# A change to a kernel

A Trainium2 kernel in raw Bass. Each change is traced through the code before it is run; then its result is given, and at the end why.

## The inputs

From the reference program:

~~~python
D_MODEL = 1024
BATCH = 1
SEQ = 512
DEPTH = 1
CHUNK = 64
EPS = 1e-6
GMLP_BLOCK = 128
GMLP_GROUPS = 4
GMLP_GROUP_DIM = 128
GMLP_WIDTH = GMLP_GROUPS * GMLP_GROUP_DIM
HG_HEADS = 8
HG_DK = 128
HG_DV = D_MODEL // HG_HEADS
HG_WIDTH = HG_HEADS * HG_DK
HG_VWIDTH = HG_HEADS * HG_DV
N_BRANCH = 2
D_FF = 4 * D_MODEL
IN_SPLITS = (GMLP_WIDTH, GMLP_WIDTH, HG_WIDTH, HG_WIDTH, HG_VWIDTH, HG_VWIDTH, D_MODEL, D_MODEL)
IN_COLS = sum(IN_SPLITS)
DEPTH_2 = 2
N_EVEN = (DEPTH_2 + 1) // 2
N_ODD = DEPTH_2 // 2
D_FF_2 = 2816
N_MOD = 9
ATT_HEADS = 4
ATT_QK_DIM = 64
ATT_V_DIM = 2 * ATT_QK_DIM
QK_COLS = ATT_HEADS * 2 * ATT_QK_DIM
ATT_WIDTH = ATT_HEADS * ATT_V_DIM
Q_BLOCK = 128
POOL_WINDOWS = (2, 4, 8, 16)
POOL_GROUPS = len(POOL_WINDOWS)
POOL_WIDTH = D_MODEL // 2
POOL_GROUP_DIM = POOL_WIDTH // POOL_GROUPS
AB_IN_WIDTH = 2 * QK_COLS + ATT_WIDTH + POOL_WIDTH
MIX_WIDTH = ATT_WIDTH + POOL_WIDTH
CONV_WIDTH = D_MODEL
CONV_K = 3
_drawn_inputs = setup_inputs
def setup_inputs(seed=0):
    out = dict(first_inputs(seed))
    for name, value in second_inputs(seed + 1).items():
        if name != "x":
            out[name + "_2"] = value
    return out
def setup_inputs(seed=0):
    import zlib
    import numpy as np
    out = dict(_drawn_inputs(seed))
    spreads = {}
    factors = {'gmlp_ln_g': 2.988,
     'gmlp_ln_b': 7.623,
     'hg_norm_g': 2.676,
     'qk_norm_g_2': 8.0,
     'lambda_q1_2': 64.0,
     'lambda_k1_2': 200.0,
     'lambda_q2_2': 4.299,
     'lambda_k2_2': 2.82,
     'subln_g_2': 2.913}
    for name, (base, spread) in spreads.items():
        noise = np.random.default_rng([zlib.crc32(name.encode()), seed]).standard_normal(out[name].shape)
        drawn = base * np.exp(spread * noise) if base else spread * noise
        out[name] = __import__('jax').numpy.asarray(drawn.astype(out[name].dtype))
    for name, factor in factors.items():
        out[name] = (out[name] * factor).astype(out[name].dtype)
    return out
~~~

## The kernel

This version passes the check below. Parts that the changes do not touch are left out, as marked.

~~~python
from contextlib import ExitStack
import concourse.bass as bass
from concourse import mybir
F32 = mybir.dt.float32
F32R = mybir.dt.float32r
I32 = mybir.dt.int32
U8 = mybir.dt.uint8
ALU = mybir.AluOpType
ACT = mybir.ActivationFunctionType
AX = mybir.AxisListType
ds = bass.ds
P = 128
EPS = 1e-6
class Steps:
    def __init__(self, sem, names, reps=1, base=0):
        self.sem, self.names, self.base, self.per = sem, list(names), base, len(names)
        assert len(set(self.names)) == self.per
        self.end = base + reps * self.per
        self.place = {n: k for k, n in enumerate(self.names)}
        self.cursor = 0
    def one(self, name):
        assert self.names[self.cursor % self.per] == name, (name, self.names[self.cursor % self.per])
        self.cursor += 1
        return 1
    def after(self, name, i=0):
        k = self.base + self.place[name] + 1
        return k + i * self.per if isinstance(i, int) else i * self.per + k
    def before(self, i=0):
        return self.base + i * self.per if isinstance(i, int) else i * self.per + self.base
# ... lines 30 to 37 left out
):
    _, S, D = x.shape
    DK = D // P
    NT = S // P
    PAN = 2 * P
    UNIT = DK * PAN
    GW = gmlp_ln_g.shape[1]
# ... lines 45 to 47 left out
    PAIRS = D // PAN
    HALVES = [64, 32, 16, 8, 4, 2, 1]
    LV = len(HALVES)
    MODS = w_ada_2.shape[2] // P
    AQ = w_ada_2.shape[2] // FFG
    AC = AQ // P
# ... lines 54 to 57 left out
    U_HG = 0
    U_GM = U_HG + 4 * PAIRS
# ... lines 60 to 83 left out
    with ctx:
# ... lines 85 to 93 left out
        def sem(name):
            return ctx.enter_context(nc.semaphore(name))
# ... lines 96 to 101 left out
        sq = sb("sq", [P, 2, S], F32)
        stats = sb("stats", [P, 2, S], F32)
        ssq, rstd = stats[:, 0, :], stats[:, 1, :]
        nt = sb("nt", [P, 2, S], F32)
        ev = sb("ev", [P, 2, 2 * S], F32)
        hid = sb("hid", [P, 2 * S], F32)
        ones = sb("ones", [P, P], F32)
# ... lines 109 to 111 left out
        cols = sb("cols", [P, 112], F32)
# ... lines 113 to 118 left out
        eps_col = sb("eps_col", [P, 1], F32)
        one_col = sb("one_col", [P, 1], F32)
# ... lines 121 to 124 left out
        def ar(name, shape, dt, kb):
            return sb(name, shape, dt, arena + kb * KB)
        c_hi = ar("c_hi", [P, DK, S], F32R, 0)
        c_lo = ar("c_lo", [P, DK, S], F32R, 16)
# ... lines 129 to 137 left out
        dif_i = ar("dif_i", [P, P], I32, 22)
        gt_f = ar("gt_f", [P, P], F32, 23)
# ... lines 140 to 146 stand in the diff
        ql = ar("ql", [P, 2, 2 * S], F32, 64)
        kl = ar("kl", [P, 2, 2 * S], F32, 72)
        def level_scores(v):
            if v == LV:
                return pm[:, 0:2, :].rearrange("p b (t n) -> p (b t) n", n=P)
# ... lines 152 to 154 left out
        eq = per_head(de)
# ... lines 156 to 159 left out
        gv = ar("gv", [P, NT, GW], F32, 56)
# ... lines 161 to 176 left out
        po = ctx.enter_context(nc.psum_tensor("po", [P, 2, 2, S], F32))
        pm = ctx.enter_context(nc.psum_tensor("pm", [P, 4, S], F32))
# ... lines 179 to 181 left out
        out_taken = [sem("out_taken0"), sem("out_taken1")]
# ... lines 183 to 187 left out
        gm_landed = sem("gm_landed")
# ... lines 189 to 192 left out
        s_r_act, s_r_dve = sem("gates_act"), sem("gates_dve")
        s_h_act, s_h_dve, s_h_pe = sem("hg_act"), sem("hg_dve"), sem("hg_pe")
        s_g_act, s_g_dve, s_g_pe = sem("gm_act"), sem("gm_dve"), sem("gm_pe")
        s_m_act, s_m_dve = sem("mix_act"), sem("mix_dve")
        s_f_act, s_f_dve, s_f_pe, s_ada = sem("ff_act"), sem("ff_dve"), sem("ff_pe"), sem("ada_dve")
        s_mods = sem("mods")
        s_w_act, s_w_dve = sem("ffn_act"), sem("ffn_dve")
# ... lines 200 to 208 left out
        for n, name in enumerate(NORMS):
# ... lines 210 to 215 left out
            if split:
                names += ["t0"]
                for k in range(1, DK):
                    names += [f"t{k}", f"lo{k - 1}"]
                names += [f"lo{DK - 1}"]
            else:
                names += [f"x{k}" for k in range(DK)]
# ... lines 223 to 243 stand in the diff
                       + [f"n{t}" for t in range(NT)] + [f"g{t}" for t in range(NT)] + [f"b{t}" for t in range(NT)]
                       + [f"{n}{g}" for g in range(4) for n in ("mb", "mu", "dl")])
        gm_pe = Steps(s_g_pe, ["ws", "mix"])
        mix_act = Steps(s_m_act, ["mh"], reps=PAIRS)
        mix_dve = Steps(s_m_dve, ["m", "ml"], reps=PAIRS, base=1)
        ff_act = Steps(s_f_act, [f"hi{v}" for v in range(4)], reps=FFG)
        ff_dve = Steps(s_f_dve, [f"{n}{v}" for v in range(4) for n in ("hid", "lo")], reps=FFG, base=1)
# ... lines 251 to 259 left out
                    ffn_dve[l, j, g] = Steps(s_w_dve, ["lo"], reps=n // 2, base=bd)
# ... lines 261 to 268 left out
        for g, w in enumerate(WIN):
            steps = w.bit_length() - 1
# ... lines 271 to 296 left out
        out_dve = Steps(s_o_dve, [f"c{t}" for t in range(NT)])
        C_MIX, C_FFN, C_FINAL, C_NG, C_CONV, C_PS, C_C, C_SUB, C_HG, C_QG = 0, 8, 16, 24, 72, 96, 100, 108, 109, 110
        def norm_cols(name):
            plain = {"mix": C_MIX, "ffn": C_FFN, "final": C_FINAL}
            if name in plain:
# ... lines 302 to 309 stand in the diff
                  "11": U_FFN[1, 0, len(GROUPS) - 1] + GROUPS[-1], "12": U_CO}
        def taken(eng, un, banks=2):
            s = un % 2
            eng.wait_ge(out_taken[s], un - s + 2 + banks)
# ... lines 314 to 322 left out
        def _(sp):
# ... lines 324 to 340 left out
            def load(slot, free, src):
# ... lines 342 to 344 left out
                dst = w_raw[:, slot, 0:kc * PAN].rearrange("p (k n) -> p k n", k=kc)
# ... lines 346 to 438 left out
        def _(pe):
# ... lines 440 to 489 left out
            for k in range(DK):
# ... lines 491 to 494 left out
                for t in range(NT):
                    mm = pe.transpose(pm[:, k % 4, t * P:(t + 1) * P], x_in[:, t, k * P:(k + 1) * P], ident[:, :])
                mm.then_inc(s_pre_pe, pre_pe.one(f"x{k}"))
            norm_sum("mix")
            def sixteenth(slot, un, tokens, j):
# ... lines 500 to 502 left out
                if tokens:
                    o = po[:, slot, :, :].rearrange("p b (t n) -> p (b t) n", n=PAN)
                    t = j // 4
                    for k in range(2 * (j % 4), 2 * (j % 4) + 2):
# ... lines 507 to 510 left out
                        mm = pe.matmul(o[:, t, :], al, wh, start=False, stop=(k == DK - 1))
                else:
# ... lines 513 to 518 left out
                    mm = pe.matmul(o, wl, a_hi[:, k, :], start=False, stop=(k == DK - 1))
                if j % 8 == 7:
                    mm.then_inc(chunk_done, 1)
# ... lines 522 to 525 left out
            def pair(p, tokens):
                u0 = p * 4 + (U_HG + 4)
                def ahead(j0, j1):
                    for j in range(j0, j1):
                        m = j // 16
                        sixteenth(m % 2, u0 + m, m in tokens, j % 16)
# ... lines 532 to 539 stand in the diff
                            pe.wait_ge(s_h_dve, hg_dve.after(f"cp{LV if v < 4 else v - 4}", p))
                    out_v = level_scores(v)
                    for t in range(2 * NT):
                        if v == LV:
                            ks, qs = kk[:, t * P:(t + 1) * P], qq[:, t * P:(t + 1) * P]
                        else:
                            ks, qs = kl[:, v % 2, t * P:(t + 1) * P], ql[:, v % 2, t * P // 2:(t + 1) * P // 2]
                        mm = pe.matmul(out_v[:, t, :], ks, qs, start=True, stop=True)
                    mm.then_inc(s_h_pe, hg_pe.one(f"s{v}"))
                    ahead(AHEAD[n], AHEAD[n + 1])
                pe.wait_ge(s_h_dve, hg_dve.after("KD", p))
                for h in range(2):
                    for j in range(NT - 1):
                        n = (NT - 1 - j) * P
                        o = (0, 384, 640)[j]
                        dst = pm[:, 2 * h + (j > 0), (0, 0, 256)[j]:(0, 0, 256)[j] + n]
                        mm = pe.matmul(dst, kd[:, h, j * P:(j + 1) * P], eq[:, h, o:o + n], start=True, stop=True)
                    mm.then_inc(s_h_pe, hg_pe.one(f"x{h}"))
                ahead(AHEAD[LV + 1], AHEAD[LV + 2])
                pe.wait_ge(s_h_act, hg_act.after("sc1", p))
                pe.wait_ge(out_taken[1], p * 4 + (U_HG + 6))
                for h in range(2):
                    for i in range(NT):
                        dst = pm[:, h, i * P:(i + 1) * P]
                        mm = pe.matmul(dst, zi[:, i, h * P:(h + 1) * P], st[:, h * NT + i, :],
                                       start=True, stop=(i == 0))
                        for j in range(i):
                            o = (0, 384, 640)[j] + (i - 1 - j) * P
                            mm = pe.matmul(dst, zi[:, j, h * P:(h + 1) * P], sc[:, h, o:o + P],
                                           start=False, stop=(j == i - 1))
                mm.then_inc(s_h_pe, hg_pe.one("o"))
# ... lines 571 to 577 stand in the diff
                pair(p, (3,))
            pair(PAIRS - 1, (2, 3))
            pe.wait_ge(gm_landed, 4 * 16)
            pe.wait_ge(s_h_dve, hg_dve.end)
            for g in range(4):
                mm = pe.transpose(pm[:, 0, g * P:(g + 1) * P], gm_in[:, 0, g * P:(g + 1) * P], ident[:, :])
            mm.then_inc(s_g_pe, gm_pe.one("ws"))
            pe.wait_ge(s_g_dve, gm_dve.after(f"b{NT - 1}"))
            for g in range(4):
                for n in range(NT):
                    mm = pe.matmul(pm[:, g, n * P:(n + 1) * P], gv[:, n, g * P:(g + 1) * P], ws_t[:, g, :],
                                   start=True, stop=True)
            mm.then_inc(s_g_pe, gm_pe.one("mix"))
# ... lines 591 to 601 left out
            down(U_OUT, DK, lambda k: pe.wait_ge(s_m_dve, mix_dve.after("ml", k // 2)))
            norm_sum("ffn")
            with pe.Fori(0, FFG) as g:
# ... lines 605 to 611 left out
                for l in range(2):
                    for j in range(AC):
                        mm = pe.matmul(pm[:, 3, l * AC + j:l * AC + j + 1], ada_acc[:, l, j * P:(j + 1) * P],
# ... lines 615 to 664 left out
            for n, (h, i) in enumerate(TILES):
# ... lines 666 to 675 left out
                for j in range(i + 1):
                    mm = pe.matmul(po[:, 1, h % 2, i * P:(i + 1) * P], vv[:, j, h * P:(h + 1) * P],
# ... lines 678 to 693 left out
            for t in range(NT):
# ... lines 695 to 698 left out
                for k in range(DK):
                    mm = pe.transpose(pm[:, 2 * (t % 2) + k // 4, (k % 4) * P:(k % 4 + 1) * P],
# ... lines 701 to 703 left out
        def _(act):
            def done(un):
                act.wait_ge(chunk_done, at(un, 2, 2))
            def norm(name):
                na, nd = norm_act[name], norm_dve[name]
                for k in range(DK):
                    wait_x(act, name, k)
                    if k >= 2:
                        act.wait_ge(s_n_dve, nd.after(f"add{k - 2}"))
                    act.activation(sq[:, k % 2, :], xT[:, k, :], ACT.Square).then_inc(s_n_act, na.one(f"sq{k}"))
# ... lines 714 to 717 left out
                act.activation(rstd[:, :], rstd[:, :], ACT.Exp, scale=-0.5).then_inc(s_n_act, na.one("rstd"))
# ... lines 719 to 721 left out
                for k in range(DK):
                    act.wait_ge(s_n_dve, nd.after(f"t{k}"))
                    act.activation(a_hi[:, k, :], nt[:, k % 2, :], ACT.Identity, bias=shift[:, k:k + 1])\
                        .then_inc(s_n_act, na.one(f"hi{k}"))
            act.wait_ge(s_pre_dve, pre_dve.after("vec"))
# ... lines 727 to 732 stand in the diff
                if m == 3:
# ... lines 734 to 744 stand in the diff
                elif step == "l":
                    act.wait_ge(s_r_act, fr_act.after("e", p))
# ... lines 747 to 772 stand in the diff
                        for i in range(j + 1, NT):
                            o = (0, 384, 640)[j] + (i - 1 - j) * P
                            src = cum[:, h * S + i * P:h * S + (i + 1) * P]
                            dst = eq[:, h, o:o + P]
                            if i == j + 1:
                                ins = act.activation(dst, src, ACT.Exp)
                            else:
                                if i - j == 2:
                                    e = h * S + (j + 2) * P - 1
                                    between = cum[:, e:e + 1]
                                else:
                                    between = small[:, h:h + 1]
                                ins = act.activation(dst, src, ACT.Exp, bias=between)
# ... lines 786 to 826 stand in the diff
            pair(PAIRS - 1, False)
            act.dma_start(gm_in[:, 0, :].rearrange("p (g n) -> p g n", g=4),
# ... lines 829 to 840 stand in the diff
                .then_inc(s_g_act, gm_act.one("gu0"))
            act.wait_ge(s_g_act, gm_act.after("gv1"))
            act.activation(gu[:, 2:4, :].rearrange("p b n -> p (b n)"), sq[:, :, :].rearrange("p b n -> p (b n)"),
                           ACT.Gelu).then_inc(s_g_act, gm_act.one("gu1"))
# ... lines 845 to 848 left out
            act.activation(mv[:, :, 1], mv[:, :, 1], ACT.Ln, bias=eps_col[:, :]).then_inc(s_g_act, gm_act.one("ln"))
            act.wait_ge(s_g_act, gm_act.after("ln"))
            act.activation(mv[:, :, 1], mv[:, :, 1], ACT.Exp, scale=-0.5).then_inc(s_g_act, gm_act.one("rs"))
            for g in range(4):
                act.wait_ge(s_g_dve, gm_dve.after(f"mu{g}"))
                act.activation(d_hi[:, g, :], gy[:, g, :], ACT.Copy).then_inc(s_g_act, gm_act.one(f"d{g}"))
            with act.Fori(0, PAIRS) as i:
                u0 = i * 4 + U_MIX
                for v in range(2):
                    done(u0 + 2 * v)
                    act.activation(ev[:, v, :], po[:, 0, :, :].rearrange("p b n -> p (b n)"), ACT.Sigmoid)\
                        .then_inc(out_taken[0], 2)
                act.wait_ge(s_m_dve, mix_dve.after("m", i))
# ... lines 862 to 968 left out
        def _(dve):
            def done(un):
                dve.wait_ge(chunk_done, at(un, 2, 2))
# ... lines 972 to 981 left out
            def norm(name, added=True):
# ... lines 983 to 992 left out
                def t(k):
                    if k >= 2:
                        dve.wait_ge(s_n_dve, nd.after(f"lo{k - 2}"))
                    dve.scalar_tensor_tensor(nt[:, k % 2, :], xT[:, k, :], gain[:, k:k + 1], rstd[:, :],
                                             ALU.mult, ALU.mult).then_inc(s_n_dve, nd.one(f"t{k}"))
                def lo(k):
                    dve.wait_ge(s_n_act, na.after(f"hi{k}"))
                    dve.scalar_tensor_tensor(a_lo[:, k, :], nt[:, k % 2, :], shift[:, k:k + 1],
                                             a_hi[:, k, :].bitcast(F32), ALU.add, ALU.subtract)\
                        .then_inc(s_n_dve, nd.one(f"lo{k}"))
# ... lines 1003 to 1007 left out
            def residual(u0, gates=None, then=None):
                for v in range(4):
# ... lines 1010 to 1013 left out
                    dve.wait_ge(out_taken[s], u0 + v - s + 2)
                    for b in range(2):
                        c = 2 * v + b
                        if gates is None:
                            ins = dve.tensor_tensor(xT[:, c, :], po[:, s, b, :], xT[:, c, :], ALU.add)
                        else:
# ... lines 1020 to 1026 stand in the diff
            dve.memset(small[:, :], 0.0).then_inc(s_pre_dve, pre_dve.one("zero"))
            dve.wait_ge(s_pre_pe, pre_pe.after("vec"))
            dve.tensor_copy(cols[:, :], pm[:, 0, 0:112]).then_inc(s_pre_dve, pre_dve.one("vec"))
            for l in range(2):
                dve.wait_ge(s_pre_pe, pre_pe.after(f"b{l}"))
                dve.tensor_copy(b_cols[:, l, :], pm[:, 1 + l, 0:MODS]).then_inc(s_pre_dve, pre_dve.one(f"b{l}"))
            dve.wait_ge(s_pre_act, pre_act.after("ec"))
            dve.tensor_scalar(c_act[:, :], c_act[:, :], 1.0, None, ALU.add).then_inc(s_pre_dve, pre_dve.one("c1"))
            dve.wait_ge(s_pre_dve, pre_dve.after("c1"))
            dve.reciprocal(c_act[:, :], c_act[:, :]).then_inc(s_pre_dve, pre_dve.one("c2"))
            dve.wait_ge(s_pre_dve, pre_dve.after("c2"))
            dve.tensor_tensor(c_act[:, :], c_act[:, :], cols[:, C_C:C_C + DK], ALU.mult)\
                .then_inc(s_pre_dve, pre_dve.one("c3"))
            for k in range(DK):
                dve.wait_ge(s_pre_pe, pre_pe.after(f"x{k}"))
                dve.tensor_copy(xT[:, k, :], pm[:, k % 4, :]).then_inc(s_pre_dve, pre_dve.one(f"x{k}"))
            def halves(buf, h):
                return buf.rearrange("p (b n) -> p b n", n=2 * h)
# ... lines 1045 to 1048 left out
            for v in range(LV):
                h = HALVES[v]
                dve.scalar_tensor_tensor(level_mask[:, v, 0:P // 2].rearrange("p (b n) -> p b n", n=h),
                                         halves(xor_i[:, :], h)[:, :, h:2 * h], float(2 * h),
                                         halves(gt_f[:, :], h)[:, :, h:2 * h],
                                         ALU.is_lt, ALU.mult).then_inc(masks_ready, 1)
            dve.tensor_scalar(level_mask[:, LV, :], dif_i[:, :], 0.0, None, ALU.is_equal).then_inc(masks_ready, 1)
# ... lines 1056 to 1101 stand in the diff
                        dve.wait_ge(s_h_dve, hg_dve.after(f"cp{v - 1 if v else LV}", p))
                def keep(v):
                    if v == LV:
                        kept, mask, got = st[:, :, :], level_mask[:, v, :].unsqueeze(1), level_scores(v)
                        shape = [P, 2 * NT, P]
                    else:
                        h = HALVES[v]
                        kept = st[:, :, :].rearrange("p t (b n) -> p t b n", n=2 * h)[:, :, :, h:2 * h]
                        mask = level_mask[:, v, 0:P // 2].rearrange("p (b n) -> p b n", n=h).unsqueeze(1)
                        got = level_scores(v).rearrange("p t (b n) -> p t b n", n=h)
# ... lines 1112 to 1123 stand in the diff
                    dve.tensor_tensor(ql[:, v % 2, 0:S].rearrange("p (b n) -> p b n", n=h), e3[:, :, h:2 * h],
                                      halves(qq[:, :], h)[:, :, h:2 * h], ALU.mult)\
                        .then_inc(s_h_dve, hg_dve.one(f"Q{v}"))
                    scores_there(v - 1 if v else LV)
                    dve.tensor_tensor(halves(kl[:, v % 2, :], h)[:, :, 0:h], e3[:, :, 0:h],
# ... lines 1129 to 1134 stand in the diff
                    c3 = cum[:, h * S:h * S + 384].rearrange("p (t n) -> p t n", n=P)
                    dve.tensor_tensor(kd[:, h, :].rearrange("p (t n) -> p t n", n=P),
                                      c3[:, :, P - 1:P].to_broadcast([P, NT - 1, P]), c3, ALU.subtract)\
                        .then_inc(s_h_dve, hg_dve.one(f"kd{h}"))
                keep(LV - 1)
                dve.wait_ge(s_h_act, hg_act.after("ekd", p))
                q3 = qq[:, :].rearrange("p (h n) -> p h n", h=2)
                k3 = kk[:, :].rearrange("p (h n) -> p h n", h=2)
                for j in range(NT - 1):
                    o, n = (0, 384, 640)[j], (NT - 1 - j) * P
                    dve.tensor_tensor(eq[:, :, o:o + n], eq[:, :, o:o + n], q3[:, :, (j + 1) * P:S], ALU.mult)\
# ... lines 1146 to 1171 stand in the diff
            dve.wait_ge(s_g_act, gm_act.after("ws"))
            dve.memset(ws_t[64:128, :, 0:64], 0.0).then_inc(s_g_dve, gm_dve.one("wz"))
            for t in range(NT):
                dve.bn_stats(bn[:, t, :], gv[:, t, :]).then_inc(s_g_dve, gm_dve.one(f"bn{t}"))
# ... lines 1176 to 1179 left out
            for t in range(NT):
                dve.tensor_scalar(gv[:, t, :], gv[:, t, :], mv[:, t, 0:1], mv[:, t, 1:2], ALU.subtract, ALU.mult)\
                    .then_inc(s_g_dve, gm_dve.one(f"n{t}"))
# ... lines 1183 to 1193 stand in the diff
                bs = gm_in[:, 1, g * P:(g + 1) * P].unsqueeze(1).to_broadcast([P, NT, P])
                dve.tensor_tensor(gy[:, g, :].rearrange("p (t n) -> p t n", n=P),
                                  pm[:, g, :].rearrange("p (t n) -> p t n", n=P), bs, ALU.add)\
# ... lines 1197 to 1203 left out
            with dve.Fori(0, PAIRS) as i:
                u0 = i * 4 + U_MIX
                for v in range(2):
                    done(u0 + 2 * v + 1)
                    dve.wait_ge(out_taken[0], u0 + 2 * v + 4)
                    dst = hid[:, :] if v == 0 else ev[:, 1, :]
                    if v == 0:
                        dve.wait_ge(s_m_dve, mix_dve.before(i))
                    dve.tensor_tensor(dst, ev[:, v, :], po[:, 1, :, :].rearrange("p b n -> p (b n)"), ALU.mult)\
                        .then_inc(out_taken[1], 2)
                dve.wait_ge(out_taken[1], u0 + 6)
                dve.tensor_tensor(hid[:, :], hid[:, :], ev[:, 1, :], ALU.add).then_inc(s_m_dve, mix_dve.one("m"))
# ... lines 1216 to 1447 left out
~~~

## The check

Each version is built for the chip and then run in the instruction-level simulator with its race detector on. The run must end, and the outputs must be finite and agree with the reference within bounds. A version can fail by a data race, a semaphore race, a deadlock, NaN or inf, wrong values, a read of memory that it has not written, or a refusal by the build. The simulator fills memory that was never written with NaN and refuses most reads of bytes that still belong to an earlier tile. The race detector takes semaphore waits and drains, with what follows from them, as order. Queue order serves between TensorE's matmuls and transposes, except in the row-tile case below; on another engine it does not order a compute instruction's write after an earlier compute instruction's read, whatever the distance. It also counts as data races, when nothing orders them, two engines on one PSUM bank and 32-partition quadrant, reads included; two matmuls from different row tiles of one tiling mode into one bank and quadrant; and two Pool instructions in which different Q7 cores both read or both write the same 16 partitions, the cores being counted from each operand's start partition. A wait on an engine's compute instruction covers its earlier compute instructions. Most reads of SBUF or PSUM bytes last written under another tensor's name are refused, padding included.

## Change 1, to the kernel above

~~~diff
--- before.py
+++ after.py
@@ -140,7 +140,7 @@
         cum = ar("cum", [P, 2 * S], F32, 32)
         kk = ar("kk", [P, 2 * S], F32, 36)
         qq = ar("qq", [P, 2 * S], F32, 40)
-        so = ar("so", [P, 2 * S], F32, 44)
+        zo = ar("zo", [P, 2 * S], F32, 44)
         st = ar("st", [P, 2 * NT, P], F32, 48)
         zi = ar("zi", [P, NT, PAN], F32, 52)
         de = ar("de", [P, 2, 2 * S], F32, 56)
@@ -223,21 +223,19 @@
             norm_dve[name] = Steps(s_n_dve, names, base=bd)
             bd = norm_dve[name].end
             norm_pe[name] = Steps(s_n_pe, ["sum"], base=n)
-        fr_act = Steps(s_r_act, ["e", "l", "eq", "k", "eo"], reps=PAIRS)
+        fr_act = Steps(s_r_act, ["e", "l", "eq", "lq", "rq", "k", "qc", "E0"], reps=PAIRS)
         fr_dve = Steps(s_r_dve, ["a", "lf", "t"] + [f"cum{j}" for j in range(2 * NT)]
-                       + ["q1", "q2", "q3", "T12", "st", "s1", "s2", "s3"], reps=PAIRS)
-        hg_act = Steps(s_h_act, [f"E{v}" for v in range(LV)]
+                       + ["T12", "st", "Dr0", "Dl0"], reps=PAIRS)
+        hg_act = Steps(s_h_act, ["E1", "eo", "E2", "E3", "lo", "E4", "ro", "E5", "E6"]
                        + [f"x{h}{j}{i}" for h in range(2) for j in range(NT - 1) for i in range(j + 1, NT)]
                        + ["ekd", "sc0", "sc1", "sqo", "lno", "rso", "yh"], reps=PAIRS)
         lv_names = []
         for v in range(LV):
-            if v == 0:
-                lv_names += ["Dr0", "Dl0"]
             if v + 1 < LV:
                 lv_names += [f"Dr{v + 1}", f"Dl{v + 1}"]
-            lv_names += [f"Q{v}", f"K{v}", f"cp{v - 1 if v else LV}"]
+            lv_names += [f"Q{v}", f"K{v}", f"cp{v - 1 if v else LV}"] + (["so"] if v == LV - 2 else [])
         hg_dve = Steps(s_h_dve, lv_names + ["kd0", "kd1", f"cp{LV - 1}", "QQ0", "QQ1", "QQ2", "KD", "y1", "y2", "yl"],
-                       reps=PAIRS)
+                       reps=PAIRS, base=1)
         hg_pe = Steps(s_h_pe, [f"s{v}" for v in [LV] + list(range(LV))] + ["x0", "x1", "o", "ss"], reps=PAIRS)
         gm_act = Steps(s_g_act, ["gv0", "gv1", "gu0", "gu1", "ws", "ln", "rs"] + [f"d{g}" for g in range(4)])
         gm_dve = Steps(s_g_dve, ["wz"] + [f"bn{t}" for t in range(NT)] + [f"ag{t}" for t in range(NT)]
@@ -302,8 +300,7 @@
                 return cols[:, plain[name]:plain[name] + DK], zero8[:, :]
             l, j = int(name[0]), int(name[1])
             return mgain[:, 3 * l + j, :], mod[:, l, 3 * j * DK:(3 * j + 1) * DK]
-        AHEAD = [9, 14, 19, 24, 29, 34, 39, 44, 49, 53, 60]
-        EVACS = [2, 5]
+        AHEAD = [8, 12, 17, 22, 27, 32, 37, 42, 51, 55, 59]
         x_unit = {"ffn": U_OUT, "final": U_FF + 8 * FFG - 4,
                   "01": U_FFN[0, 0, len(GROUPS) - 1] + GROUPS[-1], "02": U_ABO,
                   "10": U_FFN[0, 1, len(GROUPS) - 1] + GROUPS[-1],
@@ -532,8 +529,8 @@
                 ahead(0, AHEAD[0])
                 for n, v in enumerate([LV] + list(range(LV))):
                     if v == LV:
-                        pe.wait_ge(s_r_act, fr_act.after("k", p))
-                        pe.wait_ge(s_r_dve, fr_dve.after("s3", p))
+                        pe.wait_ge(s_h_dve, hg_dve.before(p))
+                        pe.wait_ge(s_r_act, fr_act.after("qc", p))
                     else:
                         pe.wait_ge(s_h_dve, hg_dve.after(f"K{v}", p))
                         if v >= 2:
@@ -571,7 +568,7 @@
                 ahead(AHEAD[LV + 2], AHEAD[LV + 3])
                 pe.wait_ge(s_h_act, hg_act.after("sqo", p))
                 for h in range(2):
-                    mm = pe.matmul(pm[:, 2 + h, :], ones[:, :], de[:, 0, h * S:(h + 1) * S], start=True, stop=True)
+                    mm = pe.matmul(pm[:, 2 + h, :], ones[:, :], kl[:, 1, h * S:(h + 1) * S], start=True, stop=True)
                 mm.then_inc(s_h_pe, hg_pe.one("ss"))
                 ahead(AHEAD[LV + 3], 64)
             with pe.Fori(0, PAIRS - 1) as p:
@@ -727,6 +724,8 @@
             act.activation(c_act[:, :], cols[:, C_C:C_C + DK], ACT.Exp, scale=-1.0)\
                 .then_inc(s_pre_act, pre_act.one("ec"))
             norm("mix")
+            def flat(buf):
+                return buf.rearrange("p b n -> p (b n)")
             def evac(m, p):
                 s = m % 2
                 done(p * 4 + (U_HG + m))
@@ -734,11 +733,9 @@
                     act.activation(zi[:, :, :], po[:, s, :, :].rearrange("p b (t n) -> p (b t) n", n=PAN), ACT.Copy)\
                         .then_inc(out_taken[s], 2)
                 else:
-                    dst = (ev[:, 0, :], sq[:, :, :].rearrange("p b n -> p (b n)"),
-                           stats[:, :, :].rearrange("p b n -> p (b n)"))[m]
-                    act.activation(dst, po[:, s, :, :].rearrange("p b n -> p (b n)"), ACT.Copy)\
+                    act.activation((ev[:, 0, :], flat(sq[:, :, :]), zo[:, :])[m], flat(po[:, s, :, :]), ACT.Copy)\
                         .then_inc(out_taken[s], 2)
-            def gates(p, step):
+            def gate_step(p, step):
                 if step == "e":
                     act.wait_ge(s_r_dve, fr_dve.after("a", p))
                     act.activation(ev[:, 1, :], ev[:, 1, :], ACT.Exp).then_inc(s_r_act, fr_act.one("e"))
@@ -747,26 +744,65 @@
                     act.activation(hid[:, :], ev[:, 1, :], ACT.Ln, bias=one_col[:, :])\
                         .then_inc(s_r_act, fr_act.one("l"))
                 elif step == "eq":
-                    act.wait_ge(out_taken[1], p * 4 + (U_HG + 4))
-                    act.activation(qq[:, :], sq[:, :, :].rearrange("p b n -> p (b n)"), ACT.Exp, scale=-1.0)\
+                    done(p * 4 + (U_HG + 1))
+                    act.activation(flat(sq[:, :, :]), flat(po[:, 1, :, :]), ACT.Exp, scale=-1.0)\
                         .then_inc(s_r_act, fr_act.one("eq"))
+                elif step == "lq":
+                    act.wait_ge(s_r_act, fr_act.after("eq", p))
+                    act.activation(flat(sq[:, :, :]), flat(sq[:, :, :]), ACT.Ln, bias=one_col[:, :])\
+                        .then_inc(s_r_act, fr_act.one("lq"))
+                elif step == "rq":
+                    act.wait_ge(s_r_act, fr_act.after("lq", p))
+                    act.activation(flat(sq[:, :, :]), flat(sq[:, :, :]), ACT.Exp, scale=-1.0)\
+                        .then_inc(s_r_act, fr_act.one("rq"))
                 elif step == "k":
                     act.wait_ge(s_r_dve, fr_dve.after("t", p))
                     act.activation(kk[:, :], ev[:, 0, :], ACT.Exp).then_inc(s_r_act, fr_act.one("k"))
+                elif step == "qc":
+                    act.wait_ge(out_taken[1], p * 4 + (U_HG + 4))
+                    act.activation(qq[:, :], flat(sq[:, :, :]), ACT.Copy).then_inc(s_r_act, fr_act.one("qc"))
                 else:
+                    act.wait_ge(s_r_dve, fr_dve.after("Dl0", p))
+                    act.activation(de[:, 0, :], de[:, 0, :], ACT.Exp).then_inc(s_r_act, fr_act.one("E0"))
+            def output_gate_step(p, step):
+                if step == "eo":
                     act.wait_ge(out_taken[0], p * 4 + (U_HG + 6))
-                    act.activation(so[:, :], stats[:, :, :].rearrange("p b n -> p (b n)"), ACT.Exp, scale=-1.0)\
-                        .then_inc(s_r_act, fr_act.one("eo"))
+                    act.activation(flat(stats[:, :, :]), zo[:, :], ACT.Exp, scale=-1.0)\
+                        .then_inc(s_h_act, hg_act.one("eo"))
+                elif step == "lo":
+                    act.wait_ge(s_h_act, hg_act.after("eo", p))
+                    act.activation(flat(stats[:, :, :]), flat(stats[:, :, :]), ACT.Ln, bias=one_col[:, :])\
+                        .then_inc(s_h_act, hg_act.one("lo"))
+                else:
+                    act.wait_ge(s_h_act, hg_act.after("lo", p))
+                    act.activation(flat(stats[:, :, :]), flat(stats[:, :, :]), ACT.Exp, scale=-1.0)\
+                        .then_inc(s_h_act, hg_act.one("ro"))
             def pair(p, more):
-                for v in range(LV):
+                for v in range(1, LV):
                     act.wait_ge(s_h_dve, hg_dve.after(f"Dl{v}", p))
                     act.activation(de[:, v % 2, :], de[:, v % 2, :], ACT.Exp).then_inc(s_h_act, hg_act.one(f"E{v}"))
-                    if v == EVACS[0]:
+                    if v == 1:
+                        output_gate_step(p, "eo")
+                    elif v == 2:
                         act.wait_ge(s_r_act, fr_act.after("k", p))
                         evac(0, p + 1)
-                    if v == EVACS[1]:
-                        act.wait_ge(s_r_dve, fr_dve.after("q3", p))
-                        evac(1, p + 1)
+                    elif v == 3:
+                        if more:
+                            gate_step(p + 1, "e")
+                        output_gate_step(p, "lo")
+                    elif v == 4:
+                        if more:
+                            gate_step(p + 1, "l")
+                        output_gate_step(p, "ro")
+                    elif v == 5:
+                        act.wait_ge(s_r_act, fr_act.after("qc", p))
+                        if more:
+                            gate_step(p + 1, "eq")
+                        else:
+                            evac(1, p + 1)
+                    elif more:
+                        gate_step(p + 1, "lq")
+                        gate_step(p + 1, "rq")
                 act.wait_ge(s_h_dve, hg_dve.after(f"K{LV - 1}", p))
                 for h in range(2):
                     for j in range(NT - 1):
@@ -786,41 +822,33 @@
                             ins.then_inc(s_h_act, hg_act.one(f"x{h}{j}{i}"))
                 act.wait_ge(s_h_dve, hg_dve.after("kd1", p))
                 act.activation(kd, kd, ACT.Exp).then_inc(s_h_act, hg_act.one("ekd"))
-                if more:
-                    gates(p + 1, "e")
                 for h in range(2):
                     act.wait_ge(s_h_pe, hg_pe.after(f"x{h}", p))
                     act.activation(sc[:, h, :].rearrange("p (b n) -> p b n", b=2), pm[:, 2 * h:2 * h + 2, 0:384],
                                    ACT.Copy).then_inc(s_h_act, hg_act.one(f"sc{h}"))
+                act.wait_ge(s_h_dve, hg_dve.after("KD", p))
                 if more:
-                    gates(p + 1, "l")
-                    gates(p + 1, "eq")
-                act.wait_ge(s_r_dve, fr_dve.after("s3", p))
+                    gate_step(p + 1, "k")
+                    gate_step(p + 1, "qc")
                 evac(2, p + 1)
                 act.wait_ge(s_h_pe, hg_pe.after("o", p))
-                act.activation(de[:, 0, :], pm[:, 0:2, :].rearrange("p b n -> p (b n)"), ACT.Square)\
-                    .then_inc(s_h_act, hg_act.one("sqo"))
+                act.activation(kl[:, 1, :], flat(pm[:, 0:2, :]), ACT.Square).then_inc(s_h_act, hg_act.one("sqo"))
+                act.wait_ge(s_h_pe, hg_pe.after("ss", p))
+                act.activation(kl[:, 1, :], flat(pm[:, 2:4, :]), ACT.Ln, bias=eps_col[:, :], scale=1.0 / P)\
+                    .then_inc(s_h_act, hg_act.one("lno"))
+                act.wait_ge(s_h_act, hg_act.after("lno", p))
+                act.activation(kl[:, 1, :], kl[:, 1, :], ACT.Exp, scale=-0.5).then_inc(s_h_act, hg_act.one("rso"))
                 if more:
-                    gates(p + 1, "k")
-                act.wait_ge(s_h_pe, hg_pe.after("ss", p))
-                act.activation(de[:, 1, :], pm[:, 2:4, :].rearrange("p b n -> p (b n)"), ACT.Ln,
-                               bias=eps_col[:, :], scale=1.0 / P).then_inc(s_h_act, hg_act.one("lno"))
-                act.wait_ge(s_h_act, hg_act.after("lno", p))
-                act.activation(de[:, 1, :], de[:, 1, :], ACT.Exp, scale=-0.5).then_inc(s_h_act, hg_act.one("rso"))
+                    gate_step(p + 1, "E0")
                 act.wait_ge(s_h_dve, hg_dve.after("y2", p))
-                act.activation(c_hi[:, ds(p * 2, 2), :].rearrange("p b n -> p (b n)"), de[:, 0, :], ACT.Copy)\
+                act.activation(flat(c_hi[:, ds(p * 2, 2), :]), hid[:, :], ACT.Copy)\
                     .then_inc(s_h_act, hg_act.one("yh"))
-                if more:
-                    gates(p + 1, "eo")
                 evac(3, p + 1)
             evac(0, 0)
-            gates(0, "e")
-            gates(0, "l")
-            evac(1, 0)
-            gates(0, "eq")
-            gates(0, "k")
+            for step in ("e", "l", "eq", "lq", "rq", "k", "qc"):
+                gate_step(0, step)
             evac(2, 0)
-            gates(0, "eo")
+            gate_step(0, "E0")
             evac(3, 0)
             with act.Fori(0, PAIRS - 1) as p:
                 pair(p, True)
@@ -829,12 +857,12 @@
                           gmlp_ws[0].rearrange("g q p -> q g p")).then_inc(gm_landed, 16)
             act.dma_start(gm_in[:, 1, :],
                           gmlp_bs.rearrange("a g n -> a (g n)").to_broadcast([P, 512])).then_inc(gm_landed, 16)
-            act.dma_start(hid[:, 0:512], gmlp_ln_g.to_broadcast([P, 512])).then_inc(gm_landed, 16)
-            act.dma_start(hid[:, 512:1024], gmlp_ln_b.to_broadcast([P, 512])).then_inc(gm_landed, 16)
+            act.dma_start(ev[:, 1, 0:512], gmlp_ln_g.to_broadcast([P, 512])).then_inc(gm_landed, 16)
+            act.dma_start(ev[:, 1, 512:1024], gmlp_ln_b.to_broadcast([P, 512])).then_inc(gm_landed, 16)
             act.wait_ge(s_h_dve, hg_dve.end)
-            for t in (0, 1):
-                taken(act, U_GM + 2 + t)
-            act.activation(gv[:, :, 0:PAN], stats[:, :, :].rearrange("p b (t n) -> p (b t) n", n=PAN), ACT.Gelu)\
+            for v in range(4):
+                taken(act, U_GM + v)
+            act.activation(gv[:, :, 0:PAN], zo[:, :].rearrange("p (t n) -> p t n", n=PAN), ACT.Gelu)\
                 .then_inc(s_g_act, gm_act.one("gv0"))
             act.activation(gv[:, :, PAN:2 * PAN], zi[:, :, :], ACT.Gelu).then_inc(s_g_act, gm_act.one("gv1"))
             act.activation(gu[:, 0:2, :].rearrange("p b n -> p (b n)"), ev[:, 0, :], ACT.Gelu)\
@@ -1020,7 +1048,7 @@
                             ins = dve.scalar_tensor_tensor(xT[:, c, :], po[:, s, b, :], gates[:, c:c + 1],
                                                            xT[:, c, :], ALU.mult, ALU.add)
                         ins.then_inc(out_taken[s], 1)
-            for s in (s_m_dve, s_f_dve, s_w_dve, s_ada, s_f_pe):
+            for s in (s_h_dve, s_m_dve, s_f_dve, s_w_dve, s_ada, s_f_pe):
                 dve.sem_inc(s, 1)
             for s in range(2):
                 dve.sem_inc(out_taken[s], 2)
@@ -1056,46 +1084,44 @@
             dve.memset(kl[:, :, :], 0.0).then_inc(masks_ready, 1)
             norm("mix", added=False)
             dve.wait_ge(masks_ready, LV + 4)
-            def gates(p):
-                dve.wait_ge(out_taken[0], p * 4 + (U_HG + 4))
-                dve.scalar_tensor_tensor(ev[:, 1, :], ev[:, 0, :], -1.0, ev[:, 0, :], ALU.mult, ALU.min)\
-                    .then_inc(s_r_dve, fr_dve.one("a"))
+            def flat(buf):
+                return buf.rearrange("p b n -> p (b n)")
+            def decay(p, step):
+                if step == "a":
+                    dve.wait_ge(out_taken[0], p * 4 + (U_HG + 4))
+                    dve.scalar_tensor_tensor(ev[:, 1, :], ev[:, 0, :], -1.0, ev[:, 0, :], ALU.mult, ALU.min)\
+                        .then_inc(s_r_dve, fr_dve.one("a"))
+                    return
                 dve.wait_ge(s_r_act, fr_act.after("l", p))
                 dve.scalar_tensor_tensor(ev[:, 1, :], ev[:, 0, :], 0.0, hid[:, :], ALU.min, ALU.subtract)\
                     .then_inc(s_r_dve, fr_dve.one("lf"))
                 dve.wait_ge(s_r_dve, fr_dve.after("lf", p))
                 dve.tensor_tensor(ev[:, 0, :], ev[:, 1, :], ev[:, 0, :], ALU.subtract)\
                     .then_inc(s_r_dve, fr_dve.one("t"))
+            def query(p):
+                dve.wait_ge(s_r_act, fr_act.after("rq", p))
+                dve.tensor_tensor(flat(sq[:, :, :]), flat(sq[:, :, :]), flat(po[:, 1, :, :]), ALU.mult)\
+                    .then_inc(out_taken[1], 2)
+            def sums(p):
                 for j in range(2 * NT):
                     dve.tensor_tensor_scan(cum[:, j * P:(j + 1) * P], ones[:, :], ev[:, 1, j * P:(j + 1) * P], 0.0,
                                            ALU.mult, ALU.add).then_inc(s_r_dve, fr_dve.one(f"cum{j}"))
-                silu(p, qq, sq, "q", "eq")
                 cv3 = cum[:, :].rearrange("p (h n) -> p h n", h=2)
                 dve.wait_ge(s_r_dve, fr_dve.after(f"cum{2 * NT - 1}", p))
                 dve.tensor_tensor(small[:, 0:2].unsqueeze(2), cv3[:, :, 2 * P - 1:2 * P], cv3[:, :, 3 * P - 1:3 * P],
                                   ALU.add).then_inc(s_r_dve, fr_dve.one("T12"))
-            def silu(p, buf, z, a, e):
-                dve.wait_ge(s_r_act, fr_act.after(e, p))
-                dve.tensor_scalar(buf[:, :], buf[:, :], 1.0, None, ALU.add).then_inc(s_r_dve, fr_dve.one(f"{a}1"))
-                dve.wait_ge(s_r_dve, fr_dve.after(f"{a}1", p))
-                dve.reciprocal(buf[:, :], buf[:, :]).then_inc(s_r_dve, fr_dve.one(f"{a}2"))
-                dve.wait_ge(s_r_dve, fr_dve.after(f"{a}2", p))
-                dve.tensor_tensor(buf[:, :], buf[:, :], z[:, :, :].rearrange("p b n -> p (b n)"), ALU.mult)\
-                    .then_inc(s_r_dve, fr_dve.one(f"{a}3"))
             def clear_scores():
                 dve.memset(st[:, :, :], 0.0).then_inc(s_r_dve, fr_dve.one("st"))
+            def exponents(v, semaphore, steps):
+                h = HALVES[v]
+                c3, d3 = halves(cum[:, :], h), halves(de[:, v % 2, :], h)
+                n = 2 * S // (2 * h)
+                mid = c3[:, :, h - 1:h].to_broadcast([P, n, h])
+                dve.tensor_tensor(d3[:, :, h:2 * h], c3[:, :, h:2 * h], mid, ALU.subtract)\
+                    .then_inc(semaphore, steps.one(f"Dr{v}"))
+                dve.tensor_tensor(d3[:, :, 0:h], mid, c3[:, :, 0:h], ALU.subtract)\
+                    .then_inc(semaphore, steps.one(f"Dl{v}"))
             def pair(p, more):
-                def exponents(v):
-                    h = HALVES[v]
-                    if v >= 2:
-                        dve.wait_ge(s_h_dve, hg_dve.after(f"K{v - 2}", p))
-                    c3, d3 = halves(cum[:, :], h), halves(de[:, v % 2, :], h)
-                    n = 2 * S // (2 * h)
-                    mid = c3[:, :, h - 1:h].to_broadcast([P, n, h])
-                    dve.tensor_tensor(d3[:, :, h:2 * h], c3[:, :, h:2 * h], mid, ALU.subtract)\
-                        .then_inc(s_h_dve, hg_dve.one(f"Dr{v}"))
-                    dve.tensor_tensor(d3[:, :, 0:h], mid, c3[:, :, 0:h], ALU.subtract)\
-                        .then_inc(s_h_dve, hg_dve.one(f"Dl{v}"))
                 def scores_there(v):
                     dve.wait_ge(s_h_pe, hg_pe.after(f"s{v}", p))
                     if v < LV:
@@ -1112,12 +1138,15 @@
                         shape = [P, 2 * NT, P // (2 * h), h]
                     dve.copy_predicated(kept, mask.to_broadcast(shape), got).then_inc(s_h_dve, hg_dve.one(f"cp{v}"))
                 for v in range(LV):
+                    if v + 1 < LV:
+                        if v >= 1:
+                            dve.wait_ge(s_h_dve, hg_dve.after(f"K{v - 1}", p))
+                        exponents(v + 1, s_h_dve, hg_dve)
+                    h = HALVES[v]
                     if v == 0:
-                        exponents(0)
-                    if v + 1 < LV:
-                        exponents(v + 1)
-                    h = HALVES[v]
-                    dve.wait_ge(s_h_act, hg_act.after(f"E{v}", p))
+                        dve.wait_ge(s_r_act, fr_act.after("E0", p))
+                    else:
+                        dve.wait_ge(s_h_act, hg_act.after(f"E{v}", p))
                     if v >= 2:
                         dve.wait_ge(s_h_pe, hg_pe.after(f"s{v - 2}", p))
                     e3 = halves(de[:, v % 2, :], h)
@@ -1129,6 +1158,16 @@
                                       halves(kk[:, :], h)[:, :, 0:h], ALU.mult)\
                         .then_inc(s_h_dve, hg_dve.one(f"K{v}"))
                     keep(v - 1 if v else LV)
+                    if v == 2 and more:
+                        decay(p + 1, "a")
+                    if v == 4 and more:
+                        decay(p + 1, "lf")
+                    if v == LV - 2:
+                        dve.wait_ge(s_h_act, hg_act.after("ro", p))
+                        dve.tensor_tensor(flat(stats[:, :, :]), flat(stats[:, :, :]), zo[:, :], ALU.mult)\
+                            .then_inc(s_h_dve, hg_dve.one("so"))
+                if more:
+                    query(p + 1)
                 for h in range(2):
                     if h:
                         scores_there(LV - 1)
@@ -1146,26 +1185,26 @@
                         .then_inc(s_h_dve, hg_dve.one(f"QQ{j}"))
                 dve.tensor_tensor(kd, kd, k3[:, :, 0:384], ALU.mult).then_inc(s_h_dve, hg_dve.one("KD"))
                 if more:
-                    gates(p + 1)
+                    sums(p + 1)
                     dve.wait_ge(s_h_pe, hg_pe.after("o", p))
                     clear_scores()
+                    exponents(0, s_r_dve, fr_dve)
                 dve.wait_ge(s_h_act, hg_act.after("rso", p))
-                dve.scalar_tensor_tensor(de[:, 0, :], pm[:, 0:2, :].rearrange("p b n -> p (b n)"),
-                                         cols[:, C_HG:C_HG + 1], de[:, 1, :], ALU.mult, ALU.mult)\
-                    .then_inc(s_h_dve, hg_dve.one("y1"))
+                dve.scalar_tensor_tensor(hid[:, :], flat(pm[:, 0:2, :]), cols[:, C_HG:C_HG + 1], kl[:, 1, :],
+                                         ALU.mult, ALU.mult).then_inc(s_h_dve, hg_dve.one("y1"))
                 dve.wait_ge(s_h_dve, hg_dve.after("y1", p))
-                dve.wait_ge(s_r_dve, fr_dve.after("s3", p))
-                dve.tensor_tensor(de[:, 0, :], de[:, 0, :], so[:, :], ALU.mult)\
+                dve.tensor_tensor(hid[:, :], hid[:, :], flat(stats[:, :, :]), ALU.mult)\
                     .then_inc(s_h_dve, hg_dve.one("y2"))
                 dve.wait_ge(s_h_act, hg_act.after("yh", p))
-                dve.tensor_tensor(c_lo[:, ds(p * 2, 2), :].rearrange("p b n -> p (b n)"), de[:, 0, :],
-                                  c_hi[:, ds(p * 2, 2), :].rearrange("p b n -> p (b n)").bitcast(F32),
+                dve.tensor_tensor(flat(c_lo[:, ds(p * 2, 2), :]), hid[:, :],
+                                  flat(c_hi[:, ds(p * 2, 2), :]).bitcast(F32),
                                   ALU.subtract).then_inc(s_h_dve, hg_dve.one("yl"))
-                if more:
-                    silu(p + 1, so, stats, "s", "eo")
-            gates(0)
+            decay(0, "a")
+            decay(0, "lf")
+            query(0)
+            sums(0)
             clear_scores()
-            silu(0, so, stats, "s", "eo")
+            exponents(0, s_r_dve, fr_dve)
             with dve.Fori(0, PAIRS - 1) as p:
                 pair(p, True)
             pair(PAIRS - 1, False)
@@ -1183,11 +1222,11 @@
             dve.wait_ge(gm_landed, 4 * 16)
             for t in range(NT):
                 dve.wait_ge(s_g_dve, gm_dve.after(f"n{t}"))
-                dve.tensor_tensor(gv[:, t, :], gv[:, t, :], hid[:, 0:512], ALU.mult)\
+                dve.tensor_tensor(gv[:, t, :], gv[:, t, :], ev[:, 1, 0:512], ALU.mult)\
                     .then_inc(s_g_dve, gm_dve.one(f"g{t}"))
             for t in range(NT):
                 dve.wait_ge(s_g_dve, gm_dve.after(f"g{t}"))
-                dve.tensor_tensor(gv[:, t, :], gv[:, t, :], hid[:, 512:1024], ALU.add)\
+                dve.tensor_tensor(gv[:, t, :], gv[:, t, :], ev[:, 1, 512:1024], ALU.add)\
                     .then_inc(s_g_dve, gm_dve.one(f"b{t}"))
             dve.wait_ge(s_g_pe, gm_pe.after("mix"))
             for g in range(4):
~~~

### Trace

1. The diff, hunk by hunk.
- Arena: `so` at 44 KB becomes `zo`, same shape.
- Steps: fr_act gains lq, rq, qc, E0. fr_dve drops q1..q3 and s1..s3 and gains Dr0, Dl0. hg_act loses E0 and gains eo, lo, ro. hg_dve gains `so`, loses Dr0/Dl0, and takes base=1.
- AHEAD is renumbered and EVACS removed.
- PE: the level-LV wait becomes hg_dve.before(p) plus qc. `ss` reads kl[:,1].
- ACT: evac(2) goes to zo. The q gate reads po[:,1] directly. Output gate steps use stats. sqo/lno/rso use kl[:,1]. yh reads hid.
- ACT, gmlp: ln_g/ln_b load into ev[:,1], gv0 reads zo, and four `taken` waits stand in front.
- DVE: sem_inc on s_h_dve. decay/query/sums/exponents are moved. `so` multiplies into stats. y1/y2/yl use hid. The ln reads use ev[:,1].

2. Do the names match program order? ACT prologue: e,l,eq,lq,rq,k,qc,E0. In pair: e at v=3, l at 4, eq at 5, lq and rq at 6, then k, qc, E0: the same. hg_act: E1,eo,E2,E3,lo,E4,ro,E5,E6, the same. DVE: v=0 gives Dr1,Dl1,Q0,K0,cp7; v=5 gives Dr6,Dl6,Q5,K5,cp4,so; v=6 gives Q6,K6,cp5; then kd0,kd1,cp6,QQ,KD,y1,y2,yl. fr_dve: a,lf,t,cum,T12,st,Dr0,Dl0. All asserts in `one` hold.

3. Base 1: `dve.sem_inc(s, 1)` raises s_h_dve to 1, so PE's before(0)=1 is met at p=0, and before(p)=1+p*per means yl(p-1). That covers y1's read of pm[:,0:2]. The lno read of pm[:,2:4] precedes rso, which y1 waits on. s7's writes are ordered after both.

4. Who frees po slot 1 now? `query` reads po[:,1] and does `.then_inc(out_taken[1], 2)` from DVE, while unit 3 is freed by ACT. Start 2, after unit 1: 4, after unit 3: 6, so qc's wait 4p+4 is right. Can the two engines' increments swap? Unit 3's chunk follows PE's wait for unit 1's release, and query(p+1) waits rq(p+1), which follows `done` of a chunk that PE started only after evac(3,p). The order is fixed. The ACT read (eq) and the DVE read share banks, but query waits rq, after eq. No bank conflict. In the last pair evac(1,4) on ACT does the release, after wait qc(3).

5. sq: eq(p+1) writes after wait qc(p), the last reader. lq and rq each wait for the step before. query waits rq, and qc waits out_taken[1]. Closed.

6. ev: evac(0,p+1) follows k(p), which waited t(p). a(p+1) writes ev[:,1], last read by the scans of p. It waits for evac(0,p+1), issued after E2's wait on Dl2(p), which covers the scans. `lf` has wait l, `t` has wait lf, and the scans come after that same wait. Closed.

7. hid serves l(p+1) and then y1(p). lf(p+1) reads hid at v=4; queue order alone would not order y1's write after it. y1 waits rso(p), ACT had earlier done k(p+1), which waits t(p+1), and that covers lf. l(p+1) against yl(p-1): ACT has waited Dl1(p), after yl. yh waits y2, yl waits yh. The last yl reads hid, and the ln loads no longer go there. DVE's mixing write to hid comes after gm_pe "mix", and PE waited hg_dve.end earlier. Closed.

8. stats and zo: eo(0) overwrites rstd, but ACT's `hi7` of norm waited t7, its last reader. eo(p+1) comes after wait y2(p). zo is read by `so` on DVE and by eo; evac(2,p+1) follows wait KD(p), which is after `so`, which waited ro, after eo. `so` waits ro before multiplying. Closed.

9. de: exponents(0) for p+1 writes de[:,0], which eq (per_head(de)) used for PE's x matmuls. DVE waits "o"(p) first, and PE waited KD. E0 waits Dl0, Q0 waits E0. exponents(1) at v=0 relies on the same "o" wait. For v>=1 the wait is K{v-1}, the last reader of that half: v=1 gives K0 for de[:,0], v=5 gives K4 for de[:,0]. The first eq write on ACT follows wait K6.

10. st: PE's old wait on s3 covered the memset. What orders memset before cp7 now? E0(p) waits Dl0(p), which is after `st` in fr_dve, and DVE waits E0(p) before Q0 and keep(LV). The same chain gives Q0 the copies kk and qq. cum(p+1) is written after DVE's wait ekd(p), covering ACT's exps of cum and `small`. k(p+1) and qc(p+1) write kk and qq after wait KD(p), covering the DVE reads. PE's s7 was waited on by cp7.

11. kl[:,1]: sqo writes after wait "o"; s5's read is earlier on PE. lno waits ss, y1 waits rso, and K1(p+1) follows y2's wait y1. Leftover halves hold finite numbers. Nothing is unwritten, since the memset fills kl once.

12. Deadlock, from AHEAD: s7 8-12, s0 -17, s1 -22, s2 -27, s3 -32, s4 -37, s5 -42, s6 -51, then -55, -59, -64. Unit 0 ends at 16, behind s0 only; a(p+1) after cp1 can proceed. Unit 1 ends at 32 behind s3; eq at v=5 needs no later level. Unit 2 starts at 32, needing evac(0,p+1) at v=2. Unit 3 starts at 48 and needs query(p+1), which follows cp5, not s6; rq needs only E6 and unit 1. Unit 2 ends at 48 before KD is needed, so evac(2) proceeds. ss precedes 59-64, and evac(3) is after yh. E0 waits Dl0, which needs "o" only. No cycle.

13. Last pair and gmlp: the ev[:,1] load is issued after ACT's y2 wait, past the last scans. `taken(act, 18)` asks out_taken[0] for 22 = 2+2*10, and `taken(act, 19)` asks slot 1 for 22. Both are reached. DVE reads ln values after gm_landed. The sigmoid write of ev[:,1] follows waits mu{g}, after b{t}.

14. zo now lives until gv0, longer than `so` did. Would gm_in, gu, gy or ws_t sit at 44-48 KB? Those lines are left out. gv is at 56 and clear of zo. gu1 waits gv1, whose source is zi, which fits gu lying over zi at 52 and away from 44. gm_in's DMA is issued before gv0, and its place is not printed. Nothing shown makes it overlap.

15. Numbers: silu as z·exp(-ln(1+exp(-z))) equals the old form; a large exp(-z) drives the factor to zero. y1 and query each have one PSUM input, keeping the Trainium skill's VectorE rule in "PSUM — Partial Sum Buffer". ACT writes are to SBUF.

16. Nothing printed breaks. The riskiest new access is y1 writing hid after lf's read; `act.wait_ge(s_r_dve, fr_dve.after("t", p))`, ahead of rso, closes it. The residual doubt is the unseen placement of gm_in against zo. The forecast is a pass.

Verdict before the run: it passes the check (chance of passing: 80 in 100).

### Result

The version passed the check.

## Why change 1 passed

A near version failed with a data race:

~~~text
RaceCondition: Single-core race (core 0)
WRITE(hid_59) without proper synchronization with prior op READ(hid_59) which is Activation instruction #178, but this WRITE is only synchronized with Activation instructions through #177. The current op is SDMA packets on HWDGE queue of Activation (qActDynamicHW) engines 0,1,2,3,4,5,6,7,8,9,10,11,12,13,14,15 (#2 on engine 0).
Prior Instruction I-7875 : ACT Activation wait:S[hg_dve]>=176 out=[dt.float32r@c_hi_75_set+3072:[[4096, 128], [1, 1024]]] in=[dt.float32@hid_59_set:[[1024, 128], [1, 1024]], 0, 1, 0] func=ActivationFunctionType.Copy  update:S[hg_act]++1
[cut]
~~~

From that version to this one:

~~~diff
--- before.py
+++ after.py
@@ -858,6 +858,6 @@
             act.dma_start(gm_in[:, 1, :],
                           gmlp_bs.rearrange("a g n -> a (g n)").to_broadcast([P, 512])).then_inc(gm_landed, 16)
-            act.dma_start(hid[:, 0:512], gmlp_ln_g.to_broadcast([P, 512])).then_inc(gm_landed, 16)
-            act.dma_start(hid[:, 512:1024], gmlp_ln_b.to_broadcast([P, 512])).then_inc(gm_landed, 16)
+            act.dma_start(ev[:, 1, 0:512], gmlp_ln_g.to_broadcast([P, 512])).then_inc(gm_landed, 16)
+            act.dma_start(ev[:, 1, 512:1024], gmlp_ln_b.to_broadcast([P, 512])).then_inc(gm_landed, 16)
             act.wait_ge(s_h_dve, hg_dve.end)
             for v in range(4):
@@ -1223,9 +1223,9 @@
             for t in range(NT):
                 dve.wait_ge(s_g_dve, gm_dve.after(f"n{t}"))
-                dve.tensor_tensor(gv[:, t, :], gv[:, t, :], hid[:, 0:512], ALU.mult)\
+                dve.tensor_tensor(gv[:, t, :], gv[:, t, :], ev[:, 1, 0:512], ALU.mult)\
                     .then_inc(s_g_dve, gm_dve.one(f"g{t}"))
             for t in range(NT):
                 dve.wait_ge(s_g_dve, gm_dve.after(f"g{t}"))
-                dve.tensor_tensor(gv[:, t, :], gv[:, t, :], hid[:, 512:1024], ALU.add)\
+                dve.tensor_tensor(gv[:, t, :], gv[:, t, :], ev[:, 1, 512:1024], ALU.add)\
                     .then_inc(s_g_dve, gm_dve.one(f"b{t}"))
             dve.wait_ge(s_g_pe, gm_pe.after("mix"))
~~~

The version holds because the layer-norm loads now go to `ev[:, 1, :]`. The change makes `hid` the scratch of `y1`, `y2`, `yh` and `yl`, so `hid` is busy until the end of the last pair. The near version still loaded `hid` there. Its message names the ACT Copy into `c_hi` that waits `S[hg_dve]>=176`. hg_dve has 44 steps per pair and base 1, so `y2` at p=3 is 1 + 132 + 43 = 176: the last `yh`.

The DMA stands behind `yh` on ACT's queue, but no wait covers `yh`'s completion. `y2` proves ACT only through `rso`, likely #177. The wait on `hg_dve.end` = 177 comes after the DMA. The last `yl` also reads `hid` unordered there (not run as a report).

For `ev[:, 1, :]`, ACT's last read is `l`(3). `lf` waits `l`, the scans follow, and ACT's waits on hg_dve in the last pair, up to `y2`, cover them. The old kernel kept the y values in `de`; its last reader of `hid` was `lf`(3), equally covered.

The rule, that issue order does not order a queue's DMA after the engine's earlier read, comes from the message.

On a chip. No chip run of this version is shown, and a pass in the simulator leaves that open.

The trace in hindsight. The forecast was right. Step 13 decided it with "issued after ACT's y2 wait, past the last scans", and step 7 saw that the last `yl` reads `hid`. Neither named the reported pair, `yh` against the DMA, nor ACT's own `l` read of `ev[:, 1, :]`, which `lf` closes.

Step 12 has two false words, both harmless. "Unit 0 ends at 16, behind s0 only": sixteenths 12 to 16 follow s7 and s0. "which needs "o" only": Dl0 also stands behind DVE's wait on `ekd`.

Step 14 rested on left-out placements; the pass settles that doubt for the simulator. Step 16 ranked `y1` after `lf` as riskiest, while the near version broke at the loads.

To carry over. When a change gives a buffer a later reader that is a compute instruction, check every DMA that fills it next: a DMA issued from the reader's own engine needs a wait or an explicit drain that proves that read complete, for example a wait on a later step of another engine that waited on it.
